# A change to a kernel

A Trainium2 kernel in raw Bass. Each change is traced through the code before it is run; then its result is given, and at the end why.

## The inputs

From the reference program:

~~~python
D_MODEL = 1024
BATCH = 1
SEQ = 512
DEPTH = 1
GRID_W = 64
CTX_LEN = 256
N_DA_HEADS = 4
DA_HEAD_DIM = 64
DA_V_DIM = 2 * DA_HEAD_DIM
QK_WIDTH = N_DA_HEADS * 2 * DA_HEAD_DIM
ATTN_WIDTH = N_DA_HEADS * DA_V_DIM
N_FOURIER_GROUPS = 4
FOURIER_GROUP_DIM = 128
FOURIER_WIDTH = N_FOURIER_GROUPS * FOURIER_GROUP_DIM
MIX_WIDTH = ATTN_WIDTH + FOURIER_WIDTH
IN_PROJ_WIDTH = 2 * QK_WIDTH + ATTN_WIDTH + FOURIER_WIDTH
ROPE_THETA = 10000.0
ROPE_AXIS_DIM = DA_HEAD_DIM // 2
Q_BLOCK = 128
N_GROUPS = 4
EXPERTS_PER_GROUP = 8
N_EXPERTS = N_GROUPS * EXPERTS_PER_GROUP
TOP_K = 2
D_EXPERT = 512
MOE_BLOCK = 128
N_MOD = 6
EPS = 1e-6
SB_HEADS = 8
SB_HEAD_DIM = 64
SB_WIDTH = SB_HEADS * SB_HEAD_DIM
SB_BLOCK = 128
GDN_HEADS = 4
GDN_HEAD_DIM = 128
GDN_WIDTH = GDN_HEADS * GDN_HEAD_DIM
GDN_CHUNK = 64
CONV_K = 4
SPLIT_SIZES = (3 * SB_WIDTH, SB_WIDTH, 3 * GDN_WIDTH, GDN_WIDTH, GDN_HEADS, GDN_HEADS, D_MODEL, D_MODEL)
_drawn_inputs = setup_inputs
def setup_inputs(seed=0):
    out = dict(first_inputs(seed))
    for name, value in second_inputs(seed + 1).items():
        if name != "x":
            out[name + "_2"] = value
    return out
def setup_inputs(seed=0):
    import zlib
    import numpy as np
    out = dict(_drawn_inputs(seed))
    spreads = {}
    factors = {'g_mix_norm': 7.408,
     'g_ffn_norm': 3.528,
     'lambda_q1': 8.0,
     'lambda_k1': 8.0,
     'lambda_k2': 36.392,
     'g_subln': 8.0,
     'b_router_group': 8.0,
     'b_router_expert': 6.302}
    for name, (base, spread) in spreads.items():
        noise = np.random.default_rng([zlib.crc32(name.encode()), seed]).standard_normal(out[name].shape)
        drawn = base * np.exp(spread * noise) if base else spread * noise
        out[name] = __import__('jax').numpy.asarray(drawn.astype(out[name].dtype))
    for name, factor in factors.items():
        out[name] = (out[name] * factor).astype(out[name].dtype)
    return out
~~~

## The kernel

This version passes the check below. Parts that the changes do not touch are left out, as marked.

~~~python
import math
from contextlib import ExitStack
import concourse.bass as bass
from concourse import mybir
import numpy as np
F32 = mybir.dt.float32
I32 = mybir.dt.int32
U32 = mybir.dt.uint32
ALU = mybir.AluOpType
ACT = mybir.ActivationFunctionType
AX = mybir.AxisListType
P = 128
D = 1024
KD = D // P
S = 512
NT = S // P
# ... lines 17 to 35 left out
B_MOE = 18
B_SECOND = B_MOE + 3 * NEXP
SECOND = ["q", "k", "v", "gate_s", "gk", "gv", "gq", "gate_g", "ms0", "w_branch_sb_2", "ms1", "mg0", "w_branch_gdn_2", "mg1"]
RING2 = 4
CLEARED = {"cs": 1, "qscale": 3, "qz": 5, "fill": 6, "xg": 9, "stage": 10, "wab": 11, "qs": 13, "state": 16}
BROADCAST = {"lambda": 1, "gt1": 3, "ffn": 11, "rbias": 12, "postb": 13}
def from_where(**counts):
    out, n = {}, 0
    for name, steps in counts.items():
        out[name] = n
        n += steps
    return out
RMS = from_where(rstd=1, orstd=H, rstd1=NT, rstd2=2 * NT, ors2=1, frs=NT)
SMALL_EXP = from_where(c_exp=1, lambda_exp=1, router_exp=2, alog_exp=1, dt_ln=1, beta_exp=1, egc=1)
TENSOR_STEP = from_where(mod_turned=1, wcs_mm=1, logits=1, ranks_mm=1, stage_turned=1, ab_mm=1, rows_turned=1)
VECTOR_STEP = from_where(modr_zero=1, silu_c=1, gains=2, wcs=2, normed=NT + NC, lambda_sums=2, chosen=1, slots=1, flag=1, row_numbers=1, prew=1, rows_zero=1, dt_abs=1, to_last=1)
NORMS = [("final", 0), ("final", 1), ("second", 0), ("final", 2), ("second", 1), ("final", 3), ("second", 2), ("second", 3)]
def at_norm(kind, q):
    return NORMS.index((kind, q)) + 1
def count_steps(kinds):
    out = {}
    for pair in range(2):
        for lv, group in kinds:
            for p in range(2):
                for kind in group:
                    key = (kind, 2 * pair + p) + ((lv,) if lv else ())
                    out[key] = len(out) + 1
    return out
SOLVE_MM = count_steps([(0, ["grow", "kk"]), (0, ["brow", "qk"]), (0, ["k", "v"]), (0, ["u0"])]
                       + [(lv, g) for lv in range(1, 6) for g in (["y"], ["t", "u"] if lv < 5 else ["u"])]
                       + [(0, ["u", "w"])])
SOLVE_DVE = count_steps([(0, ["dec", "egl", "half"]), (0, ["mt", "intra", "qe", "u0"]), (0, ["krhs", "kdec", "vrhs"]), (0, ["t0"])]
                        + [(lv, ["t", "u"] if lv < 5 else ["u"]) for lv in range(1, 6)] + [(0, ["w"])])
STICK_PLAN = []
for _h in range(8):
    for _what in ("z", "suffix", "attend"):
        STICK_PLAN.append((_what, _h))
# ... lines 73 to 79 stand in the diff
    f = np.float32
    out = {}
    row, col = np.meshgrid(np.arange(S // 64), np.arange(64), indexing="ij")
    pos = np.stack([row.reshape(-1), col.reshape(-1)], -1).astype(f)
    inv = (f(10000.0) ** (-np.arange(0, 32, 2, dtype=f) / f(32))).astype(f)
    ang = (pos[:, :, None] * inv).astype(f)
    ang = np.concatenate([ang, ang], -1).reshape(S, HD)
    two = np.concatenate([ang, ang], -1).T
    out["rope"] = np.ascontiguousarray(np.stack([np.cos(two), np.sin(two)], 1)).astype(f)
    rot = np.zeros((P, P), f)
    for m in range(P):
        b, r = m // 32 * 32, m % 32
        rot[b + (r + 16) % 32, m] = -1.0 if r < 16 else 1.0
    n = np.arange(S)
    w = 2 * np.pi * (np.outer(n, n) % S) / S
    norm = 1.0 / math.sqrt(S * P)
    seq = np.stack([np.cos(w) * norm, -np.sin(w) * norm], 0).astype(f)
    out["dft_seq"] = np.ascontiguousarray(seq.reshape(2, NT, P, S).transpose(2, 0, 1, 3))
    c = np.arange(P)
    w = 2 * np.pi * (np.outer(c, c) % P) / P
    i, j = np.meshgrid(np.arange(P), np.arange(P), indexing="ij")
    sq = {
        "ident": np.eye(P), "ones": np.ones((P, P)), "rot": rot, "cos": np.cos(w), "sin": np.sin(w),
        "before": (i < j), "neg_from": -1.0 * (i >= j), "neg_ones": -np.ones((P, P)),
        "causal": (i <= j) & (i // CHUNK == j // CHUNK),
    }
    for lv in range(6):
        b = 1 << lv
        sq[f"join{lv}"] = (j // (2 * b) == i // (2 * b)) & (j // b % 2 == 1) & (i // b % 2 == 0)
    out["squares"] = np.ascontiguousarray(np.stack([v.astype(f) for v in sq.values()], 1))
    r = np.zeros((P, 8, NEXP), f)
    r[:, 0, :] = np.arange(NEXP)
    r[:, 1, :NGRP] = np.arange(NGRP)
    for k in range(2):
        for q in range(NT):
            r[:, 2, k * NT + q] = 2 * (q * P + np.arange(P)) + k
    r[:, 3, 0] = (np.arange(P) // CAP).astype(np.int32).view(f)
# ... lines 117 to 120 left out
def program(nc, a, t, out, scratch):
    ctx = ExitStack()
    made = {}
    def sem(name):
        if name not in made:
            made[name] = ctx.enter_context(nc.semaphore(name))
        return made[name]
    with ctx:
        ring = ctx.enter_context(nc.sbuf_tensor("ring", [P, RING, BLK], F32))
# ... lines 130 to 252 left out
        ygo = at(9472, NT, 2, D)
# ... lines 254 to 287 left out
        state = at(20480, 2, H, P)
# ... lines 289 to 349 left out
            ins.then_inc(sem("act_chain"), 1)
            act.wait_ge(sem("act_chain"), act_count[0])
# ... lines 352 to 365 left out
                act.wait_ge(sem("o_mm"), i)
            nc.scalar.copy(prT.rearrange("p a b -> p (a b)"), banks(4, NKEY)).then_inc(sem("prT"), 1)
        def act_subln(act, h):
            act.wait_ge(sem("o_mm"), NT * (h + 1))
            for q in range(NT):
                act_link(act, nc.scalar.activation(oh[:, 0:P], ps[:, 6, q * P:(q + 1) * P], ACT.Square,
                                     accum_out=oss[:, q:q + 1]))
            act_link(act, nc.scalar.activation(oln, oss, ACT.Ln, scale=1.0 / P, bias=eps))
            nc.scalar.activation(orstd, oln, ACT.Exp, scale=-0.5).then_inc(sem("rms"), 1)
        @block_.sync
        def _(sp):
            def load(n, src):
                if n >= RING:
                    sp.wait_ge(sem("blocks_used"), n - RING + 1)
                dst = block(n) if src.shape[1] == KD else block4(n)
                sp.dma_start(dst, src).then_inc(sem(f"block_in_{n % RING}"), 16)
            for n, src in enumerate(before_moe()):
                if n == B_F:
                    sp.wait_ge(sem("ctx_in"), 16)
                load(n, src)
            with sp.Fori(0, NEXP // 2) as i:
                for u in range(2):
                    for w, src in enumerate(expert_weights(2 * i + u)):
                        s_ = 3 * u + w
                        sp.wait_ge(sem("blocks_used"), 6 * i + (B_MOE - RING + 1 + s_))
                        dst = ring[:, s_, :].rearrange("p (k n) -> p k n", k=src.shape[1])
                        sp.dma_start(dst, src).then_inc(sem(f"block_in_{s_}"), 16)
            sp.wait_ge(sem("vector_step"), VECTOR_STEP["flag"] + 1)
            more = sp.value_load(flag[0:1, 0:1], min_val=0, max_val=1)
            with sp.If(more > 0):
                with sp.Fori(1, ROUNDS) as r:
                    with sp.Fori(0, NEXP) as e:
                        n = NEXP * r + e - NEXP
                        sp.wait_ge(sem("blocks_used"), B_SECOND)
                        sp.wait_ge(sem("more_done"), n + 1)
                        for w, src in enumerate(expert_weights(e)):
                            sp.dma_start(ring[:, w, :].rearrange("p (k n) -> p k n", k=src.shape[1]), src).then_inc(sem("more_in"), 16)
# ... lines 403 to 410 stand in the diff
            for q in range(NT):
                sp.wait_ge(sem("out_ready"), q + 1)
                sp.dma_start(out[0, q * P:(q + 1) * P, :], yb[:, q, :]).then_inc(sem("out_sent"), 16)
            sp.wait_ge(sem("out_sent"), 16 * NT)
        @block_.gpsimd
        def _(pool):
            nc.gpsimd.memset(cs, 0.0).then_inc(sem("cleared"), 1)
            nc.gpsimd.memset(eps, EPS).then_inc(sem("cleared"), 1)
            nc.gpsimd.memset(qscale, -0.5 * math.log(P)).then_inc(sem("cleared"), 1)
            pool.wait_ge(sem("tables_in"), 144)
            nc.gpsimd.partition_broadcast(lamb.rearrange("p a b -> p (a b)"), lamv[0:1].rearrange("p a b -> p (a b)"), P).then_inc(sem("broadcast"), 1)
            pool.wait_ge(sem("mixf_mm"), H)
            for m in range(2):
                o = HD * (1 - m)
                nc.gpsimd.memset(qz[o:o + HD, :, m, :], 0.0).then_inc(sem("cleared"), 1)
            for i in range(H * NT):
                pool.wait_ge(sem("pr_scales"), i + 1)
                e1 = ex[:, i % 2, 1, :]
                nc.gpsimd.tensor_scalar(e1, e1, rz[:, 1:2], None, ALU.mult).then_inc(sem("map1_scaled"), 1)
            pool.wait_ge(sem("mod_rows"), 2)
            pool.wait_ge(sem("rotary_q"), 2 * H + H)
            for n in range(2):
                nc.gpsimd.partition_broadcast(gt1b[:, n * 512:n * 512 + 512], modr[32 * n:32 * n + 1, 1, :], P).then_inc(sem("broadcast"), 1)
                pool.wait_ge(sem("broadcast"), n + 2)
            pool.wait_ge(sem("mod_rows"), 3)
            pool.wait_ge(sem("mixa"), H)
            pool.wait_ge(sem("rows_in"), 96)
            flat = rowt.rearrange("p a b -> p (a b)")
            for dst, src in ((gffb, flat[0:1, 0:D]), (gfb, flat[0:1, D:2 * D])):
                nc.gpsimd.partition_broadcast(dst, src, P).then_inc(sem("broadcast"), 1)
            pool.wait_ge(sem("broadcast"), 5)
            for i, (dst, r, j) in enumerate(((gsb, 2, 0), (sh2b, 1, 2), (gt2b, 2, 2))):
                for n in range(2):
                    p0 = 32 * (j + n)
                    nc.gpsimd.partition_broadcast(dst[:, n * 512:n * 512 + 512], modr[p0:p0 + 1, r, :], P).then_inc(sem("broadcast"), 1)
                    pool.wait_ge(sem("broadcast"), 2 * i + n + 6)
            nc.gpsimd.memset(fill, NO_TOKEN).then_inc(sem("cleared"), 1)
# ... lines 448 to 483 left out
                pool.wait_ge(sem("rows_picked"), u + 1)
                gather(u)
            for u in range(2):
                scatter(u)
            with pool.Fori(0, NEXP // 2) as i:
                for u in range(2):
                    pool.wait_ge(sem("xg_turned"), 2 * i + (u + 1))
                    pool.wait_ge(sem(f"xg_in_{u}"), 16 * i + 16)
                    pool.wait_ge(sem("vector_step"), VECTOR_STEP["row_numbers"] + 1)
                    pick(ixr, 1, 2 * i + (u + 2), u)
                    pool.wait_ge(sem("rows_picked"), 4 * i + (2 * u + 3))
                    pool.sem_inc(sem("seen"), 1)
                    gather(u)
                    pool.wait_ge(sem(f"ye_out_{u}"), 16 * i + 16)
                    pool.wait_ge(sem("vector_step"), VECTOR_STEP["row_numbers"] + 1)
                    pick(ixw, 2, 2 * i + u, u)
                    pool.wait_ge(sem("rows_picked"), 4 * i + (2 * u + 4))
                    pool.wait_ge(sem("ye"), 2 * i + (u + 2))
                    pool.sem_inc(sem("seen"), 1)
                    scatter(u)
            for u in range(2):
                pool.wait_ge(sem(f"xg_in_{u}"), 16 * (NEXP // 2 + 1))
                pool.wait_ge(sem(f"ye_out_{u}"), 16 * (NEXP // 2 + 1))
            more = pool.value_load(flag[0:1, 0:1], min_val=0, max_val=1)
            with pool.If(more > 0):
                with pool.Fori(1, ROUNDS) as r:
                    with pool.Fori(0, NEXP) as e:
                        n = NEXP * r + e - NEXP
                        pick(ixr, 1, r * NEXP + e, 0)
                        pick(ixw, 2, r * NEXP + e, 0)
                        pool.wait_ge(sem("rows_picked"), 2 * n + (2 * NEXP + 4))
                        pool.sem_inc(sem("seen"), 1)
                        gather(0)
                        pool.wait_ge(sem("more_ye"), n + 2)
                        pool.sem_inc(sem("seen"), 1)
                        scatter(0)
                        pool.wait_ge(sem("ye_out_0"), 16 * n + 16 * (NEXP // 2 + 2))
# ... lines 521 to 527 stand in the diff
            for m in range(2):
                o = HD * (1 - m)
                pool.wait_ge(sem("cleared"), CLEARED["qs"] - 2 + m)
                nc.gpsimd.memset(qs.rearrange("p (c m) n -> p c m n", m=2)[o:o + HD, :, m, :], 0.0).then_inc(sem("cleared"), 1)
            def later_queries(x, signal):
                nc.gpsimd.affine_select(out=x[:, 0:P], in_=x[:, 0:P], compare_op=ALU.is_gt, fill=0.0, base=0,
                                        pattern=[[1, P]], channel_multiplier=-1).then_inc(sem(signal), 1)
            pool.wait_ge(sem("cleared"), CLEARED["qs"])
            for what, h in STICK_PLAN:
                for n, kb in enumerate(reversed(range(NT))):
                    if what == "z":
                        pool.wait_ge(sem("stick_sp"), 4 * h + n + 1)
                        later_queries(spz[kb], "sp_masked")
                    elif what == "suffix":
                        pool.wait_ge(sem("stick_probs"), 4 * h + n + 1)
                        later_queries(azz[kb], "probs_masked")
            causal = CAUSAL.unsqueeze(1).to_broadcast([P, NT, P])
            for pair in range(H // 2):
                for p in range(2):
                    h = 2 * pair + p
                    pool.wait_ge(sem("dec_exp"), h + 1)
                    nc.gpsimd.tensor_tensor(dec[:, p, :, :], dec[:, p, :, :], causal, ALU.mult).then_inc(sem("dec"), 1)
                for lv in range(1, 6):
                    for p in range(2):
                        n = (5 * pair + lv - 1) * 2 + p
                        pool.wait_ge(sem("solve_dve"), SOLVE_DVE["mt", 2 * pair + p])
                        if lv > 1:
                            pool.wait_ge(sem("solve_mm"), SOLVE_MM["y", 2 * pair + p, lv - 1])
                        nc.gpsimd.tensor_tensor(Mo[:, p, :, :], MT[:, p, :, :], JOIN[lv].unsqueeze(1).to_broadcast([P, NT, P]), ALU.mult)\
                            .then_inc(sem("mo"), 1)
            pool.wait_ge(sem("solve_mm"), SOLVE_MM["w", H - 1])
            nc.gpsimd.memset(state, 0.0).then_inc(sem("cleared"), 1)
            nc.gpsimd.memset(vE, 0.0).then_inc(sem("cleared"), 1)
            nc.gpsimd.memset(vO, 0.0).then_inc(sem("cleared"), 1)
            pool.wait_ge(sem("prow_in"), 16)
            nc.gpsimd.partition_broadcast(postb, prow[0:1, :], P).then_inc(sem("broadcast"), 1)
        @block_.scalar
        def _(act):
# ... lines 566 to 686 left out
            for kind, q in NORMS:
                ready, sums, logs, out_ = ("x2", ss, lnss, rstd) if kind == "final" else ("x3", ss3, ln3, rs3)
                act.wait_ge(sem(ready), q + 1)
                act_link(act, nc.scalar.activation(ygo[:, 0, 0, :], x1[:, q, :], ACT.Square, accum_out=sums[:, q:q + 1]))
# ... lines 691 to 756 left out
            def act_merge(f):
                if f % 4 < 3:
                    act.wait_ge(sem("merge_mm"), f + 1 - (f + 1) // 4)
                else:
                    act.wait_ge(sem("blocks_used"), B_SECOND + (9, 11)[f // 4])
                act_link(act, nc.scalar.activation(merged[:, f, :], bank(4 + 2 * (f % 2)), ACT.Exp, scale=-1.0))
                act_link(act, nc.scalar.activation(merged[:, f, :], merged[:, f, :], ACT.Ln, bias=ONES[:, 0:1]))
                nc.scalar.activation(merged[:, f, :], merged[:, f, :], ACT.Exp, scale=-1.0).then_inc(sem("merge_exp"), 1)
            def merge_at(*point):
                if point in MERGE_AT and MERGE_AT[point] % 3 == 2:
                    act_merge(MERGE_AT[point] // 3)
            for n in range(2 * H):
                src = (gk, gq)[n // H][:, n % H, :]
                act.wait_ge(sem("silu_done"), 16)
                if n >= 2:
                    act.wait_ge(sem("gss_mm"), n - 1)
                nc.scalar.activation(cu[:, n % 2, :], src, ACT.Square).then_inc(sem("gsq"), 1)
                if n >= 1:
                    act_norm(act, n - 1)
                merge_at("norm", n)
            act_norm(act, 2 * H - 1)
            act.wait_ge(sem("colsab"), 1)
            nc.scalar.activation(egc, colsab[:, :, 0, :], ACT.Exp).then_inc(sem("small_exp"), 1)
            for pair in range(H // 2):
                for p in range(2):
                    h = 2 * pair + p
                    act.wait_ge(sem("solve_mm"), SOLVE_MM["grow", h])
                    if pair:
                        act.wait_ge(sem("solve_dve"), SOLVE_DVE["qe", h - 2])
                    nc.scalar.activation(egrow[:, p, :], bank(2 * p), ACT.Exp).then_inc(sem("egrow"), 1)
                    act.wait_ge(sem("solve_dve"), SOLVE_DVE["dec", h])
                    d_ = dec[:, p, :, :].rearrange("p a b -> p (a b)")
                    nc.scalar.activation(d_, d_, ACT.Exp).then_inc(sem("dec_exp"), 1)
                for n in range(4):
                    merge_at("solve", pair, n)
                for lv in range(1, 6):
                    for p in range(2):
                        n = (5 * pair + lv - 1) * 2 + p
                        act.wait_ge(sem("solve_mm"), SOLVE_MM["y", 2 * pair + p, lv])
                        if lv > 1:
                            act.wait_ge(sem("solve_mm"), SOLVE_MM["u", 2 * pair + p, lv - 1])
                        nc.scalar.copy(Yl[:, p, :, :].rearrange("p a b -> p (a b)"), bank(2 * p + 1)).then_inc(sem("yl"), 1)
                for p in range(2):
# ... lines 800 to 812 stand in the diff
            act.wait_ge(sem("og_turned"), H)
            act.dma_start(prow[0:1, :], a["post_norm_w_2"]).then_inc(sem("prow_in"), 16)
            for n in range(KD, 2 * KD):
                f = n % KD
                if f % 4 < 3:
                    act.wait_ge(sem("merge_mm"), n + 1 - (n + 1) // 4)
                else:
                    act.wait_ge(sem("blocks_used"), B_SECOND + (9, 11, 12, 13)[n // 4])
                if n >= 2:
                    act.wait_ge(sem("merge_out"), n - 1)
                nc.scalar.activation(sig[:, n % 2, 0, :], bank(2 * (f % 4)), ACT.Exp, scale=-1.0).then_inc(sem("merge_exp"), 1)
            act.wait_ge(sem("merged"), KD)
            for q in range(NT):
                act.wait_ge(sem("y2_mm"), q + 1)
                act_link(act, nc.scalar.activation(junk, banks(4 * (q % 2), D), ACT.Square, accum_out=fss[:, q:q + 1]))
                act_link(act, nc.scalar.activation(fln[:, q:q + 1], fss[:, q:q + 1], ACT.Ln, scale=1.0 / D, bias=eps))
                nc.scalar.activation(frs[:, q:q + 1], fln[:, q:q + 1], ACT.Exp, scale=-0.5).then_inc(sem("rms"), 1)
        @block_.tensor
        def _(pe):
            def arrived(n):
                pe.wait_ge(sem(f"block_in_{n % RING}"), 16 * (n // RING + 1))
            def used(ins):
                return ins.then_inc(sem("blocks_used"), 1)
            def ada_round(blk, b):
                for j in range(4):
                    arrived(blk + j)
                for k in range(KD):
                    for j in range(4):
                        mm = pe.matmul(ps[32 * j:32 * j + 32, b, :], cs[:, k, :], block(blk + j)[:, k, :],
                                       start=k == 0, stop=k == KD - 1)
                        if k == KD - 1:
                            used(mm)
            pe.wait_ge(sem("vector_step"), VECTOR_STEP["silu_c"] + 1)
            ada_round(B_ADA0, 0)
            pe.wait_ge(sem("mod_rows"), 1)
            pe.wait_ge(sem("tables_in"), 144)
            for q in range(4):
# ... lines 850 to 1149 left out
                        pe.wait_ge(sem("merge_out"), f - 1)
# ... lines 1151 to 1165 left out
                        mm.then_inc(sem("merge_mm" if f % 4 < 3 else "blocks_used"), 1)
            def merge_at(*point):
                if point in MERGE_AT:
                    merge_piece(MERGE_AT[point])
            for n in range(2 * H):
# ... lines 1171 to 1174 left out
                merge_at("norm", n)
            pe.wait_ge(sem("gnormed"), 2 * H)
            for pair in range(H // 2):
# ... lines 1178 to 1189 left out
                merge_at("solve", pair, 0)
# ... lines 1191 to 1200 left out
                merge_at("solve", pair, 1)
# ... lines 1202 to 1213 left out
                merge_at("solve", pair, 2)
                for p in range(2):
                    h = 2 * pair + p
                    pe.wait_ge(sem("solve_dve"), SOLVE_DVE["u0", h])
                    pe.wait_ge(sem("solve_dve"), SOLVE_DVE["kdec", h])
                    for q in range(NT):
                        mm = pe.transpose(ps[:, 2 * p, q * P:(q + 1) * P], Um[:, p, q, :], IDENT)
                    mm.then_inc(sem("solve_mm"), 1)
                merge_at("solve", pair, 3)
                for lv in range(1, 6):
                    for p in range(2):
                        h = 2 * pair + p
                        n = (5 * pair + lv - 1) * 2 + p
                        pe.wait_ge(sem("solve_dve"), SOLVE_DVE[("t0", h) if lv == 1 else ("t", h, lv - 1)])
                        pe.wait_ge(sem("mo"), n + 1)
                        if lv == 1:
                            pe.wait_ge(sem("solve_dve"), SOLVE_DVE["vrhs", h])
                        else:
                            pe.wait_ge(sem("solve_dve"), SOLVE_DVE["u", h, lv - 1])
                        for q in range(NT):
                            mm = pe.matmul(ps[:, 2 * p + 1, q * P:(q + 1) * P], Mo[:, p, q, :], Tm[:, p, q, :], start=True, stop=True)
                        mm.then_inc(sem("solve_mm"), 1)
                    for p in range(2):
                        n = (5 * pair + lv - 1) * 2 + p
                        pe.wait_ge(sem("yl"), n + 1)
                        if lv < 5:
                            for q in range(NT):
                                mm = pe.matmul(ps[:, 2 * p, q * P:(q + 1) * P], Um[:, p, q, :], Yl[:, p, q, :], start=True, stop=True)
                            mm.then_inc(sem("solve_mm"), 1)
                        for q in range(NT):
                            mm = pe.matmul(ps[:, 2 * p + 1, q * P:(q + 1) * P], Yl[:, p, q, :], Um[:, p, q, :], start=True, stop=True)
                        mm.then_inc(sem("solve_mm"), 1)
                for p in range(2):
                    h = 2 * pair + p
                    pe.wait_ge(sem("solve_dve"), SOLVE_DVE["u", h, 5])
                    for q in range(NT):
                        mm = pe.matmul(ps[:, 2 * p, q * P:(q + 1) * P], Um[:, p, q, :], rhs[:, p, q, 0:P], start=True, stop=True)
                    mm.then_inc(sem("solve_mm"), 1)
# ... lines 1252 to 1257 stand in the diff
            for c in range(S // CHUNK):
                q = c // 2
                vp = (vE, vO)[c % 2]
                if c:
                    pe.wait_ge(sem("chunk_new"), 5 * c)
                for h in range(H):
                    mm = pe.matmul(ps[:, 0, h * P:(h + 1) * P], wT[:, h, q, :], state[:, c % 2, h, :], start=True, stop=True)
                mm.then_inc(sem("chunk_mm"), 1)
                merge_at("chunk", c)
                if c >= 2:
                    pe.wait_ge(sem("og"), c - 1)
                pe.wait_ge(sem("chunk_new"), 5 * c + 1)
                for h in range(H):
                    mm = pe.matmul(ps[:, 1, h * P:(h + 1) * P], gk[:, h, q * P:(q + 1) * P], vp[:, h * P:(h + 1) * P], start=True, stop=True)
                mm.then_inc(sem("chunk_mm"), 1)
                for h in range(H):
                    pe.matmul(ps[:, 2 + c % 2, h * P:(h + 1) * P], gq[:, h, q * P:(q + 1) * P], state[:, c % 2, h, :], start=True, stop=False)
                    mm = pe.matmul(ps[:, 2 + c % 2, h * P:(h + 1) * P], intra[:, h, q, :], vp[:, h * P:(h + 1) * P], start=False, stop=True)
                mm.then_inc(sem("chunk_mm"), 1)
            for n in range(len(MERGE_AT), 3 * KD):
                merge_piece(n)
            def gate2(f):
                if f >= 4:
                    pe.wait_ge(sem("merge_out"), KD + f - 3)
                elif f >= 2:
                    pe.wait_ge(sem("merge_out"), KD + f - 3)
                else:
                    pe.wait_ge(sem("og"), 2 * NT)
                if f % 4 == 0:
                    here(11 + 2 * (f // 4))
                by_feature(place2(11 + 2 * (f // 4)), f % 4, 2 * (f % 4)).then_inc(sem("merge_mm" if f % 4 < 3 else "blocks_used"), 1)
            def branch2(f):
                wb = ring[:, 12 % RING2, :].rearrange("p (k n) -> p k n", k=4)
                for k in range(4):
                    mm = pe.matmul(bank(2 * (f % 4) + 1), wb[:, k, f * P:(f + 1) * P], ogT[:, k, :], start=k == 0, stop=k == 3)
                mm.then_inc(sem("branch_mm" if f < KD - 1 else "blocks_used"), 1)
# ... lines 1294 to 1305 left out
                pe.wait_ge(sem("merge_out"), KD + f - 3)
# ... lines 1307 to 1320 left out
        def _(dve):
# ... lines 1322 to 1529 left out
                o = slice(64 * n, 64 * n + 64)
                link(nc.vector.tensor_copy(gt2s[o], gt2b[o, 512 * n:512 * n + 512]))
            dve.wait_ge(sem("xg_turned"), 1)
            rows_out(0)
            with dve.Fori(0, NEXP // 2) as i:
                for u in range(2):
                    dve.wait_ge(sem("gate_exp"), 2 * i + (u + 1))
                    hidden(u, 6 * i + 3 * u)
                    dve.wait_ge(sem("blocks_used"), 6 * i + (B_MOE + 3 * u + 2))
                    hidden_out(u)
                    dve.wait_ge(sem("xg_turned"), 2 * i + (u + 2))
                    rows_out(1 - u)
                    dve.wait_ge(sem("hidden_turned"), 2 * i + (u + 1))
                    hidden_turned(u)
                    dve.wait_ge(sem("blocks_used"), 6 * i + (B_MOE + 3 * u + 3))
                    dve.wait_ge(sem(f"ye_out_{u}"), 16 * i + 16)
                    result(u, "ye")
            more = dve.value_load(flag[0:1, 0:1], min_val=0, max_val=1)
            with dve.If(more > 0):
                with dve.Fori(0, (ROUNDS - 1) * NEXP) as n:
                    dve.wait_ge(sem("xg_turned"), n + (NEXP + 2))
                    rows_out(0)
                    dve.wait_ge(sem("gate_exp"), n + (NEXP + 1))
                    hidden(0, 3 * n + 3 * NEXP)
                    dve.wait_ge(sem("more_up"), n + 1)
                    hidden_out(0)
                    dve.wait_ge(sem("hidden_turned"), n + (NEXP + 1))
                    hidden_turned(0)
                    dve.wait_ge(sem("more_done"), n + 2)
                    result(0, "more_ye")
            def final_norm(q):
                dve.wait_ge(sem("rms"), RMS["rstd2"] + at_norm("final", q))
                nc.vector.scalar_tensor_tensor(out=x1[:, q, :], in0=x1[:, q, :], scalar=rstd[:, q:q + 1], in1=gfb,
                                               op0=ALU.mult, op1=ALU.mult).then_inc(sem("x3"), 1)
            def second_norm(q):
                dve.wait_ge(sem("rms"), RMS["rstd2"] + at_norm("second", q))
                nc.vector.tensor_scalar(h3[:, q, :], x1[:, q, :], rs3[:, q:q + 1], None, ALU.mult).then_inc(sem("h3"), 1)
# ... lines 1567 to 1573 stand in the diff
                    .then_inc(sem("x2"), 1)
                if q:
                    final_norm(q - 1)
                if q >= 2:
                    second_norm(q - 2)
            final_norm(NT - 1)
            second_norm(NT - 2)
            second_norm(NT - 1)
            for k in range(1, KD, 2):
                dve.wait_ge(sem("h3_turned"), k + 1)
                nc.vector.tensor_scalar(h3T[:, k, :], bank(k), prew[:, k:k + 1], None, ALU.mult).then_inc(sem("h3T_odd"), 1)
            def dve_z(h):
                for n, kb in enumerate(reversed(range(NT))):
                    dve.wait_ge(sem("stick_ln"), 4 * h + n + 1)
                    nc.vector.scalar_tensor_tensor(out=spz[kb], in0=bank(kb, S - kb * P), scalar=0.0, in1=ezz[kb],
                                                   op0=ALU.max, op1=ALU.add).then_inc(sem("stick_sp"), 1)
            def silu_end(f):
                dve.wait_ge(sem("silu_exp"), f + 1)
                x_ = cv[:, f % 2, :]
                link(nc.vector.tensor_scalar(x_, x_, 1.0, None, ALU.add))
                link(nc.vector.reciprocal(x_, x_))
                if f < 4:
                    tt(osb[:, f, :], bank(5 + f % 3), x_, ALU.mult).then_inc(sem("fill_out"), 1)
                    dve.wait_ge(sem("fill_out"), f + 1)
                elif f >= 16:
                    tt(gg[:, f - 16, :], bank(5 + f % 3), x_, ALU.mult).then_inc(sem("fill_out"), 1)
                    dve.wait_ge(sem("fill_out"), f + 1)
                else:
                    g_ = gdn[f // 4 - 1][:, f % 4, :]
                    link(tt(g_, g_, x_, ALU.mult))
                nc.vector.memset(tick, 0.0).then_inc(sem("silu_done"), 1)
                dve.wait_ge(sem("silu_done"), f + 1)
            def dve_fill(f):
                if f:
                    silu_end(f - 1)
                if 4 <= f < 16:
                    if f % 4 == 3:
# ... lines 1611 to 1658 left out
            def dve_merge(f):
                dve.wait_ge(sem("merge_exp"), f + 1)
                tt(merged[:, f, :], merged[:, f, :], bank(5 + 2 * (f % 2)), ALU.mult).then_inc(sem("merge_out"), 1)
            def merge_at(*point):
                if point in MERGE_AT and MERGE_AT[point] % 3 == 2:
                    dve_merge(MERGE_AT[point] // 3)
            dve.wait_ge(sem("tensor_step"), TENSOR_STEP["rows_turned"] + 1)
            nc.vector.tensor_copy(colsab, bank(1).rearrange("p (q c w) -> p q c w", q=NT, w=32)[:, :, 0:3, 0:H]).then_inc(sem("colsab"), 1)
            for n in range(2 * H):
# ... lines 1668 to 1670 left out
                merge_at("norm", n)
# ... lines 1672 to 1679 left out
            for pair in range(H // 2):
# ... lines 1681 to 1692 left out
                merge_at("solve", pair, 0)
# ... lines 1694 to 1698 left out
                    dve.wait_ge(sem("solve_mm"), SOLVE_MM["qk", h])
                    tt(intra[:, h, :, :], tiles(bank(2 * p + 1)), dec[:, p, :, :], ALU.mult).then_inc(sem("solve_dve"), 1)
                    tt(gq[:, h, :], gq[:, h, :], egrow[:, p, :], ALU.mult).then_inc(sem("solve_dve"), 1)
                    dve.wait_ge(sem("solve_dve"), SOLVE_DVE["mt", h])
                    link(tt(Um[:, p, :, :], MT[:, p, :, :], JOIN[0].unsqueeze(1).to_broadcast([P, NT, P]), ALU.mult))
                    nc.vector.scalar_tensor_tensor(out=Um[:, p, :, :], in0=Um[:, p, :, :], scalar=-1.0,
                                                   in1=IDENT.unsqueeze(1).to_broadcast([P, NT, P]), op0=ALU.mult, op1=ALU.add).then_inc(sem("solve_dve"), 1)
                merge_at("solve", pair, 1)
                for p in range(2):
                    h = 2 * pair + p
                    dve.wait_ge(sem("solve_mm"), SOLVE_MM["k", h])
                    tt(rhs[:, p, :, P:2 * P], tiles(bank(2 * p)), by_row(bg[:, :, h:h + 1]), ALU.mult).then_inc(sem("solve_dve"), 1)
                    tt(tiles(gk[:, h, :]), tiles(bank(2 * p)), by_row(colsab[:, :, 2, h:h + 1]), ALU.mult).then_inc(sem("solve_dve"), 1)
                    dve.wait_ge(sem("solve_mm"), SOLVE_MM["v", h])
                    tt(rhs[:, p, :, 0:P], tiles(bank(2 * p + 1)), by_row(colsab[:, :, 1, h:h + 1]), ALU.mult).then_inc(sem("solve_dve"), 1)
                merge_at("solve", pair, 2)
                for p in range(2):
                    dve.wait_ge(sem("solve_mm"), SOLVE_MM["u0", 2 * pair + p])
                    nc.vector.tensor_copy(Tm[:, p, :, :], tiles(bank(2 * p))).then_inc(sem("solve_dve"), 1)
                merge_at("solve", pair, 3)
                for lv in range(1, 6):
                    for p in range(2):
                        h = 2 * pair + p
                        if lv < 5:
                            dve.wait_ge(sem("solve_dve"), SOLVE_DVE[("t0", h) if lv == 1 else ("t", h, lv - 1)])
                            dve.wait_ge(sem("solve_mm"), SOLVE_MM["t", h, lv])
                            tt(Tm[:, p, :, :], Tm[:, p, :, :], tiles(bank(2 * p)), ALU.subtract).then_inc(sem("solve_dve"), 1)
                        dve.wait_ge(sem("solve_mm"), SOLVE_MM["u", h, lv])
                        if lv > 1:
                            dve.wait_ge(sem("solve_dve"), SOLVE_DVE["u", h, lv - 1])
                        tt(Um[:, p, :, :], Um[:, p, :, :], tiles(bank(2 * p + 1)), ALU.subtract).then_inc(sem("solve_dve"), 1)
                for p in range(2):
                    h = 2 * pair + p
                    dve.wait_ge(sem("solve_mm"), SOLVE_MM["w", h])
                    nc.vector.tensor_copy(wT[:, h, :, :], tiles(bank(2 * p + 1))).then_inc(sem("solve_dve"), 1)
            def square_sums(q):
                dve.wait_ge(sem("og"), 2 * q + 2)
# ... lines 1736 to 1741 stand in the diff
                vp = (vE, vO)[c % 2]
                dve.wait_ge(sem("chunk_mm"), 3 * c + 1)
                dve.wait_ge(sem("u"), H)
                tt(vp[o].rearrange("p (h n) -> p h n", h=H), gv[o].rearrange("p h (q n) -> p h q n", q=NT)[:, :, c // 2, :],
                   ps[o, 0, :].rearrange("p (h n) -> p h n", h=H), ALU.subtract).then_inc(sem("chunk_new"), 1)
                dve.wait_ge(sem("chunk_mm"), 3 * c + 2)
                if c:
                    dve.wait_ge(sem("chunk_new"), 5 * c)
                for h in range(H):
                    nc.vector.scalar_tensor_tensor(out=state[:, (c + 1) % 2, h, :], in0=state[:, c % 2, h, :], scalar=egl[:, h, c:c + 1],
                                                   in1=ps[:, 1, h * P:(h + 1) * P], op0=ALU.mult, op1=ALU.add).then_inc(sem("chunk_new"), 1)
# ... lines 1753 to 1760 stand in the diff
                link(tt(tiles(og[:, q, :]), tiles(og[:, q, :]), ors2[:, 4 * q:4 * q + 4].unsqueeze(2).to_broadcast([P, H, P]), ALU.mult))
                tt(og[:, q, :], og[:, q, :], gg[:, q, :], ALU.mult).then_inc(sem("ogated"), 1)
            for h in range(H):
                dve.wait_ge(sem("og_turned"), h + 1)
                nc.vector.tensor_scalar(ogT[:, h, :], bank(2 * h + 1), gnw, None, ALU.mult).then_inc(sem("ogT"), 1)
            for n in range(KD, 2 * KD):
                f = n % KD
                dve.wait_ge(sem("merge_exp"), n + 1)
                s0, s1 = sig[:, n % 2, 0, :], sig[:, n % 2, 1, :]
                link(nc.vector.tensor_scalar(s1, s0, 1.0, None, ALU.add))
                link(nc.vector.reciprocal(s1, s1))
                if f < KD - 1:
                    dve.wait_ge(sem("branch_mm"), n)
                else:
                    dve.wait_ge(sem("blocks_used"), B_SECOND + 14)
                tt(s1, s1, bank(2 * (f % 4) + 1), ALU.mult).then_inc(sem("merge_out"), 1)
                dve.wait_ge(sem("merge_out"), n + 1)
                tt(merged[:, f, :], merged[:, f, :], s1, ALU.add).then_inc(sem("merged"), 1)
            dve.wait_ge(sem("broadcast"), BROADCAST["postb"])
            for q in range(NT):
                dve.wait_ge(sem("rms"), RMS["frs"] + q + 1)
                nc.vector.scalar_tensor_tensor(out=yb[:, q, :], in0=banks(4 * (q % 2), D), scalar=frs[:, q:q + 1], in1=postb,
                                               op0=ALU.mult, op1=ALU.mult).then_inc(sem("y_scaled"), 1)
                dve.wait_ge(sem("y_scaled"), q + 1)
                tt(yb[:, q, :], yb[:, q, :], x1[:, q, :], ALU.add).then_inc(sem("out_ready"), 1)
def kernel(**inputs):
    import concourse.bacc as bacc
    from concourse.bass_utils import run_bass_kernel_spmd
    nc = bacc.Bacc("TRN2", target_bir_lowering=False, num_devices=1)
    arrays, a, t = {}, {}, {}
    tables = constants()
    del tables["names"]
    for held, views, prefix in ((inputs, a, "in_"), (tables, t, "table_")):
        for name, value in held.items():
            value = np.ascontiguousarray(value)
            arrays[prefix + name] = value
# ... lines 1797 to 1806 left out
~~~

## The check

Each version is built for the chip and then run in the instruction-level simulator with its race detector on. The run must end, and the outputs must be finite and agree with the reference within bounds. A version can fail by a data race, a semaphore race, a deadlock, NaN or inf, wrong values, a read of memory that it has not written, or a refusal by the build. The simulator fills memory that was never written with NaN and refuses most reads of bytes that still belong to an earlier tile.

## Change 1, to the kernel above

~~~diff
--- before.py
+++ after.py
@@ -73,7 +73,7 @@
         if _what != "attend" or _h % 2 == 0:
             STICK_PLAN.append(("fill", sum(w == "fill" for w, _ in STICK_PLAN)))
 MERGE_AT = {point: n for n, point in enumerate(
-    [("norm", 0), ("norm", 3), ("norm", 6)] + [("solve", pair, n) for pair in range(2) for n in range(4)] + [("chunk", c) for c in range(8)])}
+    [("norm", n) for n in (1, 4, 6, 7)] + [("solve", pair, n) for pair in range(2) for n in range(4)] + [("state", 0)] + [("chunk", c) for c in range(8)])}
 COLS2 = {"q": 0, "k": 512, "v": 1024, "gate_s": 1536, "gq": 2048, "gk": 2560, "gv": 3072,
          "gate_g": 3584, "ab": 4096, "ms0": 4104, "ms1": 4616, "mg0": 5128, "mg1": 5640}
 def constants():
@@ -403,8 +403,8 @@
                 sp.wait_ge(sem("more_done"), (ROUNDS - 1) * NEXP + 1)
             for m, src in enumerate(second_weights()):
                 if m == 1:
-                    for n in range(2):
-                        sp.wait_ge(sem(f"y_in_{n}"), 32)
+                    for q in range(NT):
+                        sp.wait_ge(sem(f"y_in_{q}"), 16)
                 sp.wait_ge(sem("blocks_used"), B_SECOND + m - (RING if m < RING2 else RING2) + 1)
                 dst = ring[:, m % RING2, :].rearrange("p (k n) -> p k n", k=src.shape[1])
                 sp.dma_start(dst, src).then_inc(sem(f"block_in_{m % RING2}"), 16)
@@ -521,7 +521,7 @@
                         pool.wait_ge(sem("vector_step"), VECTOR_STEP["row_numbers"] + 1)
             y = scratch["y"].rearrange("(q p k c) n -> q p (k c n)", p=P, k=2, c=2)
             for q in range(NT):
-                pool.dma_start(ygo[:, q, :, :].rearrange("p k n -> p (k n)"), y[q]).then_inc(sem(f"y_in_{q // 2}"), 16)
+                pool.dma_start(ygo[:, q, :, :].rearrange("p k n -> p (k n)"), y[q]).then_inc(sem(f"y_in_{q}"), 16)
             pool.wait_ge(sem("x2"), NT)
             nc.gpsimd.memset(wab, 0.0).then_inc(sem("cleared"), 1)
             pool.wait_ge(sem("x3"), NT)
@@ -800,13 +800,14 @@
                     h = 2 * pair + p
                     act.wait_ge(sem("solve_mm"), SOLVE_MM["u", h])
                     nc.scalar.copy(gv[:, h, :], bank(2 * p)).then_inc(sem("u"), 1)
+            merge_at("state", 0)
             for c in range(S // CHUNK):
                 o = slice(CHUNK * (c % 2), CHUNK * (c % 2) + CHUNK)
                 merge_at("chunk", c)
                 act.wait_ge(sem("chunk_mm"), 3 * c + 3)
                 nc.scalar.copy(og[o, c // 2, :], ps[o, 2 + c % 2, :]).then_inc(sem("og"), 1)
-            act_merge(KD - 2)
-            act_merge(KD - 1)
+            for f in range(len(MERGE_AT) // 3, KD):
+                act_merge(f)
             act.wait_ge(sem("oss2"), NT)
             act_link(act, nc.scalar.activation(oln2, oss2, ACT.Ln, scale=1.0 / P, bias=eps))
             nc.scalar.activation(ors2, oln2, ACT.Exp, scale=-0.5).then_inc(sem("rms"), 1)
@@ -1252,6 +1253,7 @@
                     for q in range(NT):
                         mm = pe.matmul(ps[:, 2 * p + 1, q * P:(q + 1) * P], rhs[:, p, q, P:2 * P], Um[:, p, q, :], start=True, stop=True)
                     mm.then_inc(sem("solve_mm"), 1)
+            merge_at("state", 0)
             pe.wait_ge(sem("cleared"), CLEARED["state"])
             pe.wait_ge(sem("u"), H)
             pe.wait_ge(sem("solve_dve"), SOLVE_DVE["w", H - 1])
@@ -1567,7 +1569,7 @@
             dve.wait_ge(sem("tensor_step"), TENSOR_STEP["stage_turned"] + 1)
             nc.vector.tensor_copy(small[:, 200:256], ps[:, 7, 0:56]).then_inc(sem("vector_step"), 1)
             for q in range(NT):
-                dve.wait_ge(sem(f"y_in_{q // 2}"), 32)
+                dve.wait_ge(sem(f"y_in_{q}"), 16)
                 y0, y1 = ygo[:, q, 0, :], ygo[:, q, 1, :]
                 link(nc.vector.scalar_tensor_tensor(out=x1[:, q, :], in0=y0, scalar=wgt[:, 0, q:q + 1], in1=x1[:, q, :], op0=ALU.mult, op1=ALU.add))
                 nc.vector.scalar_tensor_tensor(out=x1[:, q, :], in0=y1, scalar=wgt[:, 1, q:q + 1], in1=x1[:, q, :], op0=ALU.mult, op1=ALU.add)\
@@ -1736,6 +1738,7 @@
                 link(tt(ogs, og[:, q, :], og[:, q, :], ALU.mult))
                 nc.vector.tensor_reduce(oss2[:, 4 * q:4 * q + 4], ogs.rearrange("p (h n) -> p h n", h=H), AX.X, ALU.add).then_inc(sem("oss2"), 1)
                 dve.wait_ge(sem("oss2"), q + 1)
+            merge_at("state", 0)
             dve.wait_ge(sem("cleared"), CLEARED["state"])
             for c in range(S // CHUNK):
                 o = slice(CHUNK * (c % 2), CHUNK * (c % 2) + CHUNK)
@@ -1753,8 +1756,8 @@
                 merge_at("chunk", c)
                 if c % 2 and c >= 3:
                     square_sums((c - 3) // 2)
-            dve_merge(KD - 2)
-            dve_merge(KD - 1)
+            for f in range(len(MERGE_AT) // 3, KD):
+                dve_merge(f)
             square_sums(NT - 1)
             dve.wait_ge(sem("rms"), RMS["ors2"] + 1)
             for q in range(NT):
~~~

### Trace

1. Hunks in order.
- `MERGE_AT`: 19 points become 21. The norm points go from 0, 3, 6 to 1, 4, 6, 7, and `("state", 0)` is added before the chunks.
- SP: waits `y_in_0..3` at 16 instead of `y_in_0..1` at 32.
- Pool: each of the four DMAs into `ygo[:, q]` increments its own `y_in_{q}`.
- ACT: state point added; the tail becomes `range(len(MERGE_AT) // 3, KD)`.
- PE: state point after the "w" matmuls.
- DVE: waits `y_in_{q}` at 16 per q; state point before the `cleared` wait; same tail range.
- Touched: PSUM banks 4 to 7, `merged`, `merge_mm`, `merge_exp`, `merge_out`, `blocks_used`, `ygo`.

2. Numbering. New pieces: norm 1, 4, 6, 7 are 0 to 3; solve(0, 0..3) are 4 to 7; solve(1, 0..3) are 8 to 11; state is 12; chunk c is 13 + c, up to 20. ACT and DVE act where n % 3 == 2: f=0 at norm 6, f=1 at solve(0,1), f=2 at solve(1,0), f=3 at solve(1,3), f=4 at chunk 1, f=5 at chunk 4, f=6 at chunk 7. The tail range starts at 21 // 3 = 7, so f=7 alone remains. PE's `range(len(MERGE_AT), 3 * KD)` gives 21, 22, 23. Had the tail stayed at KD-2, f=6 would run twice; it does not. Each f runs once on all three engines, in ascending order.

3. Do the waits of `act_merge` still match? For f=0, 1, 2 they are `merge_mm` 1, 2, 3; f=3 waits `blocks_used` B_SECOND+9; f=4 waits 5 - 1 = 4; f=5 gives 5; f=6 gives 7 - 1 = 6; f=7 waits B_SECOND+11. PE's last piece of each f signals `"merge_mm" if f % 4 < 3 else "blocks_used"`, so the sixth `merge_mm` is f=6. The counts follow f, not position, and agree.

4. Bank reuse on PE: `pe.wait_ge(sem("merge_out"), f - 1)`. Its guarding condition is left out; taken at each f from 2. f=2 starts at piece 6, solve(0,2), needing `merge_out` 1 from norm 6. f=3 starts at piece 9, solve(1,1), needing 2 from solve(0,1). f=4 starts at state, needing 3 from solve(1,0). f=5 starts at chunk 2, needing 4 from solve(1,3). f=6 starts at chunk 5, needing 5 from chunk 1. f=7 starts at piece 21, needing 6 from chunk 4. Every producer lies earlier in DVE order.

5. Can a moved merge close a cycle?
- norm 6: ACT issues `gsq` 7 and `act_norm(5)`, then waits `merge_mm` 1. PE needs `gsq` 7 before its piece, already issued. DVE's merge waits `merge_exp` 1 only.
- solve(0,1): ACT reaches its merges only after both `dec_exp`, which need SOLVE_DVE "dec" of the first group, issued by DVE before its point (0,1). PE reaches piece 5 after its second group.
- solve(1,0): DVE stops in `dve_merge(2)` after "dec", "egl", "half" for h=2, 3. ACT needs exactly "dec" of those heads, plus "qe" of h-2, from the previous pair. PE has done "grow" and "kk". No cycle.
- solve(1,3): DVE has issued "t0" before its point and PE "u0" before piece 11. ACT does `act_merge(3)` before any `yl`; PE wants `yl` only in the level loop, after piece 11.

6. Middle and last chunk. Chunk 1: PE does matmul one, piece 14, then waits `chunk_new` 6, which DVE gives before its merge. ACT has copied chunk 0's `og`, then waits `merge_mm` 4, from piece 14. DVE's merge follows its state updates, so PE has all it needs. Chunk 7: ACT waits `merge_mm` 6 from piece 20, then copies `og`. DVE merges f=6, does `square_sums(2)`, then f=7, then `square_sums(3)`. ACT does f=7 before waiting `oss2` 4, and f=7 needs only PE's tail. Nothing waits backward.

7. Weights. Piece 12 starts f=4 and takes `ms1`, entry 10. SP loads m=10 at `blocks_used` B_SECOND + 10 - 4 + 1 = +7, reached when `gq` is consumed, before any solve. m=11 waits for 8. m=12 waits for 9, from piece 11. The earlier schedule starves no load.

8. The state point itself: piece 12 has 12 % 3 == 0, so ACT and DVE do nothing. PE inserts matmuls on bank 5 between the "w" matmuls (banks 1 and 3) and chunk matmuls (banks 0 to 3). Neither pool's `memset(state)` nor `wT` depends on it.

9. Per-q loads. Each `y_in_q` gets one DMA's 16, and the Trainium skill's DMA page says only the full 16 means all data landed; one semaphore per in-flight transfer is the form it recommends. DVE at q=0 now reads `ygo[:, 0]` while the DMA into `ygo[:, 1]` may run: disjoint rows. ACT then writes scratch `ygo[:, 0, 0, :]` after `x2` 1. That count comes after DVE's read of y0 is closed by `link` and its read of y1 by the increment. Only the q=0 DMA writes those bytes, and it landed. At q=2 `second_norm(0)` writes `h3[:, 0, :]` while q=3 may be in flight. If `h3` lay on `ygo[:, 3]`, those unread bytes would already have been destroyed before the change, so a correct earlier result excludes that overlap. SP's four waits at 16 hold back m=1 until all four landed, as the two at 32 did.

10. Piece 3 at norm 7, now before `pe.wait_ge(sem("gnormed"), 2 * H)`. It starts f=1, whose gate goes to bank 6. Who used bank 6 last? Fill 19: 5 + 19 % 3 = 6, read by DVE in `silu_end(19)`. STICK_PLAN has 16 + 4 = 20 fills, so 19 is the last. `gnormed` covers that read for what PE writes behind its wait. At norm 7 PE holds `gsq` 8; ACT's `silu_done` 16 by itself does not cover fill 19, and the waits of `act_norm`, which `gsq` 8 carries too, are in lines left out. Other candidates: DVE waits `rows_turned` before its norms, so PE issues that transpose before `gnormed`; and piece 0, earlier on PE, uses the branch operand and bank 5. Lines 1151 to 1165 and 1611 to 1658, holding the piece's waits and the place of `silu_end(19)`, are left out. Whether the norm sums (lines 1171 to 1174) touch banks 6 or 7 is also unseen. No printed line shows a conflict.

11. `merged[:, 3, :]` is now written in the second solve, earlier than chunk 0, and f=4 to f=6 shift earlier in the chunks. The address of `merged` is left out, so an alias with solve buffers cannot be checked. Slices 0, 1 and 2 were already written during norm and solve, which speaks mildly for a separate area.

12. Weighing: counts, order, bank reuse and block loads all close, and the y split is sound. The riskiest new access is piece 3 at norm 7; it rests on unseen waits, with a PSUM data race as the likeliest failure. For the printed accesses, `pe.wait_ge(sem("merge_out"), f - 1)` closes reuse of banks 4 to 7, and `dve.wait_ge(sem(f"y_in_{q}"), 16)` closes the loads. The forecast is a pass, with a data race as the alternative.

Verdict before the run: it passes the check (chance of passing: 75 in 100).

### Result

The version passed the check.

## Why change 1 passed

A near version failed with a data race:

~~~text
RaceCondition: Single-core race (core 0)
WRITE(ring) without proper synchronization with prior op WRITE(ring) which is DVE instruction #848, but this WRITE is only synchronized with DVE instructions through #843.
Prior Instruction I-6008 : DVE TensorTensor wait:S[merge_exp]>=7 out=[dt.float32@ring_set+23552:[[24576, 128], [1, 512]]] in=[dt.float32@ring_set+23552:[[24576, 128], [1, 512]], dt.float32@ps_set+2560:[[4096, 128], [1, 512]]] op=AluOpType.mult  update:S[merge_out]++1
[cut]
~~~

From that version to this one:

~~~diff
--- before.py
+++ after.py
@@ -807,6 +807,6 @@
                 act.wait_ge(sem("chunk_mm"), 3 * c + 3)
                 nc.scalar.copy(og[o, c // 2, :], ps[o, 2 + c % 2, :]).then_inc(sem("og"), 1)
-            act_merge(KD - 2)
-            act_merge(KD - 1)
+            for f in range(len(MERGE_AT) // 3, KD):
+                act_merge(f)
             act.wait_ge(sem("oss2"), NT)
             act_link(act, nc.scalar.activation(oln2, oss2, ACT.Ln, scale=1.0 / P, bias=eps))
@@ -1757,6 +1757,6 @@
                 if c % 2 and c >= 3:
                     square_sums((c - 3) // 2)
-            dve_merge(KD - 2)
-            dve_merge(KD - 1)
+            for f in range(len(MERGE_AT) // 3, KD):
+                dve_merge(f)
             square_sums(NT - 1)
             dve.wait_ge(sem("rms"), RMS["ors2"] + 1)
~~~

The easiest place to break is the tail. With 21 points in `MERGE_AT`, the last, `("chunk", 7)`, has index 20. Since 20 % 3 == 2, ACT and DVE already process f = 6 there. A tail of `act_merge(KD - 2)` and `dve_merge(KD - 2)` would process f = 6 again. `for f in range(len(MERGE_AT) // 3, KD)` starts at 21 // 3 = 7, so each slice is done once.

The near version kept the old tail. Its message names DVE instruction #848, a multiply waiting `S[merge_exp]>=7` and reading `ps_set+2560`. That is 2560 / 512 = bank 5, which is `bank(5 + 2 * (f % 2))` for f = 6. The conflicting writer is not named. It is likely the second `act_merge(6)`, whose wait, `merge_mm` at 6, was already met and does not order it after DVE's multiply on slice 6. It would rewrite `merged[:, 6, :]` while DVE multiplies it in place. The message says that write is synchronized with DVE only through #843.

The rule comes from the code and the message: the sigmoid chain and the in-place product on one slice must run once, with `merge_exp` ordering product after chain. Nothing orders a repeated chain after the product.

The remaining waits follow f, and PE's printed wait is `merge_out` at f - 1 (its guard is left out), so the earlier points keep their pairing. The four `y_in_{q}` semaphores each count one DMA's full 16, as the Trainium skill's DMA page asks.

On a chip. No chip run of this version is shown, and a pass in the simulator leaves that open.

The trace in hindsight. Step 2 decided it: it numbered the 21 points, found f = 6 at chunk 7, and saw that an unchanged tail "would run twice", the near version's fault.

Step 5 is false in "before any `yl`": f = 3 falls in pair 1, and ACT issued ten `yl` increments in pair 0; only those of pair 1 come later.

Steps 4, 10 and 11 touch left-out lines: the guard of the `merge_out` wait, the piece's other waits, and the address of `merged`. The pass settles steps 10 and 11 for this simulator run only; whether fill 19's read of bank 6 is ordered by an explicit wait is still not printed. The message puts slice 6 of `merged` at `ring_set+23552`, inside ring storage, which step 11 could not know.

To carry over. When a schedule table for interleaved pieces grows, recount which whole items it now finishes, and check that the leftover loop on every engine starts at exactly the next one.
